# A change to a kernel

A Trainium2 kernel in raw Bass. Each change is traced through the code before it is run; then its result is given, and at the end why.

## The inputs

From the reference program:

~~~python
D_MODEL = 1024
BATCH = 1
SEQ = 256
DEPTH = 2
DEC_BATCH = 8
DEC_SEQ = 8
PAST_LEN = 2048
PAGE_SIZE = 128
D_MIX = D_MODEL
D_A = D_MIX // 2
N_A = 64
H_A = D_A // N_A
D_B = D_MIX - D_A
H_B = 4
DK_B = D_B // H_B
R_W = 64
R_A = 64
R_G = 128
RWKV_COLS = 3 * D_A + R_W + R_A + R_G
MLSTM_COLS = 4 * D_B + 2 * H_B
IN_COLS = RWKV_COLS + MLSTM_COLS
RWKV_SPLITS = [D_A, 2 * D_A, 3 * D_A, 3 * D_A + R_W, 3 * D_A + R_W + R_A]
MLSTM_SPLITS = [2 * D_B, 3 * D_B, 4 * D_B, 4 * D_B + H_B]
CONV_W = 4
CHUNK = 64
D_FF = 2816
ALPHA = (2.0 * DEPTH) ** 0.25
BETA = (8.0 * DEPTH) ** -0.25
LN_EPS = 1e-5
GN_EPS = 64e-5
MH_EPS = 1e-6
kernel_name = 'hymba_rwkv7_mlstm_macaron_deepnorm_step'
~~~

The reference program's inputs, by name, type and shape:

~~~text
x_prompt: float32 [1, 256, 1024]
x_sample: float32 [8, 8, 1024]
state_shift: float32 [2, 8, 1792]
state_wkv: float32 [2, 8, 8, 64, 64]
state_conv: float32 [2, 8, 3, 1024]
state_C: float32 [2, 8, 4, 128, 128]
state_n: float32 [2, 8, 4, 128]
state_m: float32 [2, 8, 4]
ffn1_wg: float32 [2, 1024, 2816]
ffn1_wu: float32 [2, 1024, 2816]
ffn1_wd: float32 [2, 2816, 1024]
ln1_g: float32 [2, 1024]
ln1_b: float32 [2, 1024]
w_in: float32 [2, 1024, 3848]
mu_shift: float32 [2, 1792]
w0: float32 [2, 512]
w2: float32 [2, 64, 512]
a0: float32 [2, 512]
a2: float32 [2, 64, 512]
g2: float32 [2, 128, 512]
k_k: float32 [2, 512]
k_a: float32 [2, 512]
r_k: float32 [2, 8, 64]
gn_g: float32 [2, 512]
gn_b: float32 [2, 512]
conv_w: float32 [2, 4, 1024]
conv_b: float32 [2, 1024]
i_bias: float32 [2, 4]
f_bias: float32 [2, 4]
mh_g: float32 [2, 512]
w_out: float32 [2, 1024, 1024]
ln2_g: float32 [2, 1024]
ln2_b: float32 [2, 1024]
ffn2_wg: float32 [2, 1024, 2816]
ffn2_wu: float32 [2, 1024, 2816]
ffn2_wd: float32 [2, 2816, 1024]
ln3_g: float32 [2, 1024]
ln3_b: float32 [2, 1024]
~~~

## The kernel

This version passes the check below. Parts that the changes do not touch are left out, as marked.

~~~python
import math
from contextlib import ExitStack
import concourse.bass as bass
from concourse import mybir
ALU = mybir.AluOpType
ACT = mybir.ActivationFunctionType
F32 = mybir.dt.float32
F32R = mybir.dt.float32r
AX_X = mybir.AxisListType.X
P = 128
NEG = -1e30
E_HALF = math.exp(-0.5)
class Signal:
    def __init__(self, sem, n, head=0):
        self.sem, self.n, self.head = sem, n, head
    def by(self, L, k):
        return L * self.n + (self.head + k)
def hymba_kernel(nc, I, O):
    DEPTH, DM, FF = I["ffn1_wg"].shape
    TP = I["x_prompt"].shape[1]
    SB, ST, _ = I["x_sample"].shape
    TS = SB * ST
    T = TP + TS
    HA, NA = I["state_wkv"].shape[2:4]
    HB, DK = I["state_C"].shape[2:4]
# ... lines 26 to 35 left out
    NPC = TP // CH
    NCH = NPC + 1
    NJ = DA // P
    NRW = 3 * NJ + 2
    NQK = 2 * DB // P
# ... lines 41 to 44 left out
    SEG = LEAD + ST
    S0C = LEAD + TP
    W = S0C + SB * SEG
    NTT = 3
    TT = [(0, P), (P, P), (2 * P, TS)]
    assert T == 320 and TP == 2 * P and NA == CH == TS and 2 * NA == P == DK and RW == CH and KT == 8 and ST == 8
# ... lines 51 to 61 left out
    MT = (*(("v", h) for h in range(HB)), ("o", 0), ("o", 1), *(("qk", n) for n in range(NQK)), ("o", 2), ("o", 3))
    MCOL = {"qk": 0, "v": NQK, "o": NQK + HB}
# ... lines 64 to 66 left out
    with ExitStack() as ctx:
# ... lines 68 to 75 left out
        ring = sb("ring", [P, 2 * RS * KT * P])
# ... lines 77 to 83 left out
        spare = sb("spare", [P, 2 * KT * T])
# ... lines 85 to 97 left out
        segneg = sb("segneg", [HB, TS])
# ... lines 99 to 116 left out
        scratch = sb("scratch", [P, SCW])
        OPEN = 2 * NFF * T
        def area(at, *dims, rows=P, of=scratch):
            n = math.prod(dims)
            assert at + n <= of.shape[1], (at, dims)
            v = of[0:rows, at:at + n]
            if len(dims) == 1:
                return v
            names = " ".join(f"d{i}" for i in range(len(dims)))
            return v.rearrange(f"p ({names}) -> p {names}", **{f"d{i}": d for i, d in enumerate(dims)})
# ... lines 127 to 138 left out
        xrows = area(OPEN, NTT, DM)
        last_rows = area(0, 2, DM, of=spare)
        token_var, token_sd, token_root, token_shift = (area(17408 + 8 * i, NTT) for i in range(4))
        token_parts = area(17440, NTT, 2, 6)
        token_stats = area(17480, NTT, 2)
        zflat = z[:, :, :].rearrange("p a b -> p (a b)")
        gatew = area(OPEN + 2 * P, KT, CH // 2)
        gate_parts = area(0, T, of=zflat)
# ... lines 147 to 153 left out
        cols = area(3952, NTT, 5, HB)
# ... lines 155 to 169 left out
        qk = area(12744, NQK, T)
# ... lines 171 to 173 left out
        e2 = area(4 * T, NJ, T, of=zflat)
        pq_wide = area(16584, NQK - 1, W)
        pq_last = area(0, 1, W, of=zflat)
        pq = [pq_wide[:, n, :] for n in range(NQK - 1)] + [pq_last[:, 0, :]]
        NCQ = 3
        cq = [area((1 + i) * W, W, of=zflat) for i in range(NCQ)]
        scores = area(21064, NCH, NJ, 2, 2, CH)
        uv = area(16584, NCH, NJ, 2, CH)
        bkh = area(0, NJ, NCH, 2, CH, of=spare)
        ati = area(2560, NCH, NJ, CH, of=spare)
        t1 = area(2560 + NCH * NJ * CH, NCH, NJ, CH, of=spare)
# ... lines 185 to 193 left out
        sdec = area(9736, NJ, NA)
        rsb = area(9992, NJ, NA)
        ysq = area(10248, NJ, NA)
        rsb_s = area(20168, NJ, NA)
        ctail = area(9224, 2, P, rows=5 * END_BLOCK)
# ... lines 199 to 204 stand in the diff
        wkv_rows = area(6144, SB, NJ // 2, P, of=ring)
        C0 = raw[:, :, :].rearrange("p h (b e) -> p h b e", b=SB)
        OWN = SB // 2 * ST
        qm = area(15304, HB, SB * (OWN + ST))
# ... lines 209 to 215 stand in the diff
        def by_head(t):
            return [t[..., q * NA:(q + 1) * NA] for q in range(2)]
        bktm = [by_head(area(2560, SB, P, of=spare)), [area(20424, SB, NA), area(4314, SB, NA)],
                by_head(area(0, SB, P, of=spare)), by_head(area(15304, SB, P))]
        wkv_out = area(5384, SB, NJ, NA)
# ... lines 221 to 223 left out
        bank = [ctx.enter_context(nc.psum_tensor(f"bank{i}", [P, 512], F32)) for i in range(8)]
# ... lines 225 to 230 left out
        rows_in = [signal(f"rows_in{n}", 0, 16) for n in range(NTT)]
# ... lines 232 to 288 left out
        cols_turned = signal("cols_turned", 1)
        cols_ready = signal("cols_ready", 1)
        kv_turned = signal("kv_turned", 2 * NTT)
        kv_ready = signal("kv_ready", 2 * NTT)
        og_ready = signal("og_ready", 1)
        tile_mm = signal("tile_mm", NTT)
        wlog_ready = signal("wlog_ready", NTT)
        wexp_ready = signal("wexp_ready", NTT)
        tile_w = signal("tile_w", NTT)
        num_mm = signal("num_mm", NTT)
        num_ready = signal("num_ready", NTT)
        caug_ready = signal("caug_ready", 2)
# ... lines 301 to 305 left out
        hmean_ready = signal("hmean_ready", 2)
        hsq_ready = signal("hsq_ready", 2)
        hvar_ready = signal("hvar_ready", 2)
        hsd_ready = signal("hsd_ready", 2)
        h_ready = signal("h_ready", 2)
        vmask_ready = signal("vmask_ready", HB // 2)
        left_mm = signal("left_mm", 13)
        left_done = signal("left_done", 13)
# ... lines 314 to 319 left out
        NLV = [6] * NPC + [3]
        NSTEP = sum(NLV)
        t1_mm = signal("t1_mm", NSTEP - NCH)
        t1_ready = signal("t1_ready", NSTEP)
        x_mm = signal("x_mm", NSTEP)
        x_copied = signal("x_copied", NSTEP)
        side_mm = signal("side_mm", 19)
        side_copied = signal("side_copied", 19 - (NCH + 1) // 2)
# ... lines 328 to 364 left out
        y_out = signal("y_out", 0, 32 * NTT)
# ... lines 366 to 369 left out
        def seqs(ap):
            s = ap.shape
            names = " ".join(f"q{i}" for i in range(len(s) - 1))
            return ap.rearrange(f"{names} (b t) -> {names} b t", t=ST)
# ... lines 374 to 390 left out
        def heads4(b, at=0):
# ... lines 392 to 435 left out
        def gate_columns(pe, L):
# ... lines 437 to 440 left out
            for n in range(NTT):
# ... lines 442 to 446 left out
            for h in range(0, HB, 2):
                own = (2 * 5 + 1) * HB + h
                last = pe.matmul(bank[4][PART[1], own:own + 1], row[:, 2, 2 * P:T], sel[:, h + 1, 0:1],
                                 start=True, stop=True)
            last.then_inc(cols_turned.sem, 1)
        def keys_of_tile(pe, L, n):
# ... lines 453 to 456 left out
            for h in range(HB):
                last = turn(pe, bank[4 + n][0:rows, h * DK:(h + 1) * DK], qk[:, HB + h, at:at + rows])
                if n == 2 and h % 2 == 0:
                    last = turn(pe, bank[4 + n][PART[1], h * DK:(h + 1) * DK], qk[:, HB + h + 1, at:at + rows])
# ... lines 461 to 471 left out
            last.then_inc(kv_turned.sem, 1)
        def tile_scores(pe, L, n):
            at, rows, _ = tile_views(n)
            if n == 0:
# ... lines 476 to 483 stand in the diff
                        pe.transpose(bank[b][:, h * rows:(h + 1) * rows],
                                     cols[0:rows, n, i, h:h + 1].broadcast_to([rows, P]), ident[0:rows, 0:rows])
            for h in range(HB):
# ... lines 487 to 492 stand in the diff
        def add_of(h):
            b, at = (6, h) if h < 3 else (5, 1)
            return bank[b][:, at * (DK + 1):(at + 1) * (DK + 1)]
        def tile_values(pe, L, n):
# ... lines 497 to 503 stand in the diff
                    pe.matmul(num_of(h, rows), qh[:, h, 0:rows], Caug[:, h, :], start=False, stop=True)
            for h in range(HB):
                last = pe.matmul(add_of(h), kt[0:rows, n, h, :], va[0:rows, n, h, :], start=True, stop=True)
            last.then_inc(num_mm.sem, 1)
        def samples_at(h):
            return slice(h // 2 * (DK + 1), h // 2 * (DK + 1) + DK)
# ... lines 510 to 516 stand in the diff
                last.then_inc(inter_mm.sem, 1)
            pe.wait_ge(qm_ready.sem, qm_ready.by(L, h + 2))
            for b in range(SB // 2):
                for q in range(2):
                    for half in range(2):
                        at = half * (SB // 2) * (OWN + ST) + b * OWN
                        pe.matmul(bank[4][(2 * q + half) * OWN:(2 * q + half + 1) * OWN, samples_at(h)],
                                  qm[:, h + q, at:at + OWN], C0[:, h + q, half * (SB // 2) + b, :],
                                  start=(b == 0), stop=False, skip_group_check=True)
            for q, part in enumerate(PART):
                last = pe.matmul(bank[4][part, h // 2 * (DK + 1):(h // 2 + 1) * (DK + 1)], wexp[0:TS, h + q, 0:TS],
# ... lines 528 to 541 stand in the diff
            if kind == "C":
                g, half, q = i // 4, i // 2 % 2, i % 2
                pe.wait_ge(vmask_ready.sem, vmask_ready.by(L, g + 1))
# ... lines 545 to 551 stand in the diff
            elif kind == "N":
                for h in range(HB):
                    last = pe.matmul(b[:, h * SB:(h + 1) * SB], kt[0:TS, 2, h, :], bmask[0:TS, :],
                                     start=True, stop=True)
            else:
                pe.wait_ge(left_done.sem, left_done.by(L, u))
                last = turn(pe, b[0:HB + SB * HB, 0:P], nout[:, :])
# ... lines 559 to 565 stand in the diff
            return k - (NCH + 1) // 2 if k >= KEYS else 1 + max(0, k - VALUES) // 2
        def side_bank(k):
            return bank[5] if VALUES <= k < KEYS and (k - VALUES) % 2 else bank[7]
        def side(pe, L, k):
            if k == 0:
                pe.wait_ge(kv_ready.sem, kv_ready.by(L, 4))
            elif VALUES + 2 <= k <= KEYS and (k - VALUES) % 2 == 0:
                pe.wait_ge(tokens_copied.sem, tokens_copied.by(L, (k - VALUES) // 2))
            elif k == KEYS:
                pe.wait_ge(tokens_copied.sem, tokens_copied.by(L, (NCH + 1) // 2))
            elif k == VALUES + 1:
                pe.wait_ge(kv_ready.sem, kv_ready.by(L, 2 * NTT))
            else:
                pe.wait_ge(side_copied.sem, side_copied.by(L, copied_by_scalar(k)))
# ... lines 580 to 582 left out
            elif k < KEYS:
# ... lines 584 to 589 left out
            elif k < RVS:
                if k == KEYS:
                    pe.wait_ge(bkh_ready.sem, bkh_ready.by(L, 1))
                for j in range(NJ):
                    last = pe.transpose(b[:, j * P:(j + 1) * P],
                                        bkh[:, j, k - KEYS, :, :].rearrange("p s t -> p (s t)"), ident[:, :])
            elif k < ENDS:
                for n, c in enumerate(RV[k - RVS]):
# ... lines 598 to 629 left out
        def product(pe, L, n):
            lv, c = LEVELS[n]
            pe.wait_ge(x_copied.sem, x_copied.by(L, max(LEVELS.index((lv - 1, c)) + 1, NCH - 1)))
# ... lines 633 to 674 left out
        def samples_memory_products(pe, L, j):
            if j == 0:
                pe.wait_ge(side_copied.sem, side_copied.by(L, copied_by_scalar(NSIDE)))
            sums = bank[3][:, :].rearrange("p (j s t) -> p j s t", j=NJ, s=2)
            for b in range(SB):
                for q, part in enumerate(PART):
                    last = pe.matmul(sums[part, j, :, b * ST:(b + 1) * ST], s0[part, b, j, :],
                                     ar[part, j, NPC, :, b * ST:(b + 1) * ST], start=True, stop=True)
# ... lines 683 to 707 left out
        def samples_memory_after(pe, L, i):
            j = MEMORIES[i]
            if i == 0:
                pe.wait_ge(left_done.sem, left_done.by(L, NLEFT))
# ... lines 712 to 720 left out
        def recurrence(pe, L):
            for c in range(NPC):
                if c == 0:
                    pe.wait_ge(x_copied.sem, x_copied.by(L, NSTEP))
                    pe.wait_ge(side_copied.sem, side_copied.by(L, copied_by_scalar(ENDS)))
# ... lines 726 to 791 left out
        def tensor_mixers(pe, L):
# ... lines 793 to 803 left out
            tile_scores(pe, L, 0)
            pe.wait_ge(score_ready.sem, score_ready.by(L, 2 * NCH))
            for n in range(NSTEP):
# ... lines 807 to 810 left out
                    if n > NCH:
                        grow(pe, L, n - 1)
                if n in SIDE_AT:
                    side(pe, L, SIDE_AT.index(n))
# ... lines 815 to 821 stand in the diff
                    if LEFT_AT[u] == n:
# ... lines 823 to 832 stand in the diff
            if t == 0:
                act.wait_ge(vec_ready.sem, vec_ready.by(L, 1))
            b, mu = bank[t % RS], vec[:, V_MU + n:V_MU + n + 1]
            act.activation(tails[:, :, n], b[:, TP - 1:T:ST], ACT.Copy)
            act.activation(rm[:, n, 1:TP], b[:, 0:TP - 1], ACT.Identity, scale=mu)
            act.activation(seqs(rm[:, n, TP:T])[:, :, 1:ST], seqs(b[:, TP:T])[:, :, 0:ST - 1], ACT.Identity,
                           scale=mu).then_inc(prev_ready.sem, 1)
        def mlstm_tile_out(act, L, t):
# ... lines 841 to 847 left out
            else:
                act.activation(pq[n][:, LEAD:S0C], b[:, 0:TP], ACT.Copy)
                act.activation(hist(pq[n])[:, :, LEAD:SEG], seqs(b[:, TP:T]), ACT.Copy)
                last = act.activation(ends[:, :, :, n], b[:, TP - ST:T].rearrange("p (s t) -> p s t", t=ST)[
                    :, :, ST - LEAD:ST], ACT.Copy)
            last.then_inc(out_ready.sem, 1)
        def silu_of(act, L, n):
            act.wait_ge(conv_ready.sem, conv_ready.by(L, n + 1))
            c = cq[n % NCQ]
            act.activation(qk[:, n, 0:TP], c[:, 0:TP], ACT.Silu)
            act.activation(seqs(qk[:, n, TP:T]), hist(c)[:, :, 0:ST], ACT.Silu).then_inc(qk_ready.sem, 1)
# ... lines 859 to 877 left out
        def first_exponents(act, L):
            act.preload_act_table_set("natural_log_exp_and_others")
            act.wait_ge(absf_ready.sem, absf_ready.by(L, 1))
            act.activation(row[:, 2, :], row[:, 2, :], ACT.Exp, scale=-1.0)
            act.wait_ge(cum_ready.sem, cum_ready.by(L, 1))
            act.activation(e1[:, :, :], cum[:, :, :], ACT.Exp, scale=-E_HALF).then_inc(exp_ready.sem, 1)
        def logarithms(act, L):
# ... lines 885 to 889 left out
            act.activation(kksq[:, :, :], kksq[:, :, :], ACT.Exp, scale=-0.5).then_inc(kk_norm.sem, 1)
        def second_exponents(act, L):
            act.wait_ge(cumx_ready.sem, cumx_ready.by(L, 1))
            act.activation(e2[:, :, :], e2[:, :, :], ACT.Exp, scale=-E_HALF).then_inc(exp_ready.sem, 1)
            act.activation(lw[:, :, :], cum[:, :, :], ACT.Exp, scale=E_HALF).then_inc(exp_ready.sem, 1)
        def copy_gate_columns(act, L):
            act.wait_ge(cols_turned.sem, cols_turned.by(L, 1))
            act.activation(n0[:, :, :], bank[4][:, 64:64 + SB * HB].rearrange("p (b h) -> p b h", b=SB), ACT.Copy)
            for n in range(NTT):
# ... lines 899 to 901 left out
                act.activation(cols[0:rows, n, 0:2, :], src[:, 0:2, :], ACT.Exp)
                act.activation(cols[0:rows, n, 2:kept, :], src[:, 2:kept, :], ACT.Copy)
            own = (2 * 5 + 1) * HB
            last = act.activation(cols[PART[1], 2, 1, 0:HB:2], bank[4][PART[1], own:own + HB:2], ACT.Exp)
# ... lines 906 to 917 left out
        def copy_values(act, L, n):
            rows = TT[n][1]
            act.wait_ge(kv_turned.sem, kv_turned.by(L, NTT + n + 1))
# ... lines 921 to 930 left out
        def output_gains(act, L, first, last):
            for h in range(first, last):
                gained = act.activation(og[:, h, :], og[:, h, :], ACT.Identity, scale=vec[:, V_MH + h:V_MH + h + 1])
            if last == HB:
# ... lines 935 to 948 stand in the diff
                        "p (h d) -> p h d", h=2), ACT.Copy)
                last.then_inc(num_ready.sem, 1)
                return
            act.activation(num[0:rows, n, 0:3, :], bank[4][0:rows, 0:3 * (DK + 1)].rearrange("p (h d) -> p h d", h=3),
                           ACT.Copy)
# ... lines 954 to 966 stand in the diff
                hsd_ready.sem, 1)
        def copy_side(act, L, k):
            act.wait_ge(side_mm.sem, side_mm.by(L, k + 1))
            b = side_bank(k)
            if k < VALUES:
                last = act.activation(tail[:, :], b[0:(SB + 1) * NRW, 0:P], ACT.Copy)
            elif k < KEYS:
# ... lines 974 to 976 left out
            elif k < RVS:
                last = act.activation(bkt[k - KEYS][:, :, :, :].rearrange("p j q n -> p (j q n)"), b[:, :], ACT.Copy)
            elif k < ENDS:
                chunks_ = RV[k - RVS]
                last = act.activation(yr[:, slot(chunks_[0]):slot(chunks_[-1]) + 1, :, :].rearrange(
                    "p c j v -> p (c j v)"), b[:, 0:len(chunks_) * NJ * NA], ACT.Copy)
            elif k < MEMS:
                for i, (s0_, s1_) in enumerate(END_ROWS):
                    rows = slice(0, (s1_ - s0_) * END_BLOCK)
# ... lines 986 to 991 stand in the diff
        def copy_growth(act, L, n):
            lv, c = LEVELS[n]
            act.wait_ge(x_mm.sem, x_mm.by(L, n + 1))
            for q in range(2):
# ... lines 996 to 1015 left out
        def scalar_recurrence(act, L, split_hi):
            for c in range(NPC):
# ... lines 1018 to 1034 left out
                if c == 0:
                    act.wait_ge(left_done.sem, left_done.by(L, NLEFT))
# ... lines 1037 to 1055 left out
        def scalar_mixers(act, L, split_hi):
            act.drain()
            output_gains(act, L, 0, 2)
            for n in range(NTT):
                copy_keys(act, L, n)
            for n in range(NTT):
                copy_values(act, L, n)
                if n == 0:
                    output_gains(act, L, 2, HB)
            act.preload_act_table_set("natural_log_exp_and_others")
            for n in range(NSTEP):
                if n < NCH:
                    copy_growth(act, L, n)
# ... lines 1069 to 1090 stand in the diff
            return t.rearrange("p j (c t) -> p j c t", t=CH)
        def col(at, j):
            return vec[:, at + j:at + j + 1]
        def level_mask(lv):
            return bcast(lvmask[:, lv, :].rearrange("p (o t) -> p o t", o=1), 1, NJ)
        def presets(dve, L):
# ... lines 1097 to 1100 left out
            dve.tensor_tensor(rm[:, :, TP:T:ST], bank[6][:, 0:NRW * SB].rearrange("p (b n) -> p n b", b=SB),
# ... lines 1102 to 1120 left out
        def gate_sums(dve, L):
# ... lines 1122 to 1132 left out
            dve.tensor_copy(row[:, 2, TP:T], g_[:, TP:T])
            dve.drain()
            tt(lim[:, 0:1], b_[:, P - 1:P], m_[:, P - 1:P], ALU.add)
            tt(row[:, 2, TP:T:ST], g_[:, TP:T:ST], lim[:, 8:8 + SB], ALU.max)
            dve.drain()
            dve.tensor_tensor_scan(m_[:, P:TP], ones[0:HB, :], g_[:, P:TP], lim[:, 0:1], ALU.mult, ALU.max)
            dve.tensor_tensor_scan(m_[:, TP:T], segneg[:, :], row[:, 2, TP:T], 0.0, ALU.add, ALU.max)
            dve.drain()
            tt(lim[:, 1:2], b_[:, TP - 1:TP], m_[:, TP - 1:TP], ALU.add)
            tt(lim[:, 16:16 + SB], b_[:, TP + ST - 1:T:ST], m_[:, TP + ST - 1:T:ST], ALU.add)
            ts(row[:, 5, :], m_, -1.0, None, ALU.mult)
            ts(row[:, 6, P:TP], m_[:, P:TP], -1.0, lim[:, 0:1], ALU.mult, ALU.add)
            per_seq = lambda ap: bcast(ap.rearrange("h (b t) -> h b t", t=1), 2, ST)
            tt(seqs(row[:, 6, TP:T]), per_seq(lim[:, 8:8 + SB]), seqs(m_[:, TP:T]), ALU.subtract)
# ... lines 1147 to 1149 left out
            stt(out=seqs(row[:, 2, TP:T]), in0=seqs(g_[:, TP:T]), scalar=LOG_KSCALE,
                in1=per_seq(m_[:, TP + ST - 1:T:ST]), op0=ALU.add, op1=ALU.subtract).then_inc(rows_ready.sem, 1)
# ... lines 1152 to 1174 left out
        def decayed_queries(dve, L):
            dve.wait_ge(exp_ready.sem, exp_ready.by(L, 1))
            dve.tensor_tensor(ar[:, :, :, 1, :], chunks(rm[:, 0:NJ, :]), chunks(e1[:, :, :]), ALU.mult)
            dve.tensor_copy(dlast[:, :, 0:NPC], e1[:, :, CH - 1:TP:CH])
            dve.tensor_copy(dlast[:, :, NPC:NPC + SB], e1[:, :, TP + ST - 1:T:ST]).then_inc(dlast_ready.sem, 1)
# ... lines 1180 to 1214 left out
        def conv(dve, L, n):
# ... lines 1216 to 1222 left out
                if j:
                    dve.drain()
                    last = dve.scalar_tensor_tensor(out=out, in0=src, scalar=w, in1=out, op0=ALU.mult, op1=ALU.add)
                else:
                    dve.tensor_scalar(out, src, w, vec[:, V_CB + n:V_CB + n + 1], ALU.mult, ALU.add)
# ... lines 1228 to 1234 stand in the diff
                                                op0=ALU.add, op1=ALU.add)
# ... lines 1236 to 1249 stand in the diff
            if n == 2:
                dve.wait_ge(qm_zero.sem, qm_zero.by(L, 1))
# ... lines 1252 to 1258 stand in the diff
                else:
                    last = dve.scalar_tensor_tensor(out=Caug[:, h, :], in0=Caug[:, h, :],
                                                    scalar=rexp[:, h * P + P - 1:h * P + P], in1=add_of(h),
                                                    op0=ALU.mult, op1=ALU.add)
            last.then_inc(caug_ready.sem, 1)
        def inter_sums(dve, L):
            dve.wait_ge(inter_mm.sem, inter_mm.by(L, 1))
            sel_b = bcast(bmask[0:TS, :].rearrange("p (o b) -> p o b", o=1), 1, HB)
            dve.tensor_tensor(inter[0:TS, 0:HB * SB].rearrange("p (h b) -> p h b", h=HB),
                              bank[6][0:TS, 0:HB * SB].rearrange("p (h b) -> p h b", h=HB), sel_b,
                              ALU.mult).then_inc(inter_read.sem, 1)
            dve.drain()
            dve.tensor_reduce(inter[0:TS, 32:36], inter[0:TS, 0:HB * SB].rearrange("p (h b) -> p h b", h=HB), AX_X,
                              ALU.add)
        def head_views(g):
            rows, at, tiles = ((P, 0, slice(0, 2)), (TS, 48, slice(2, 3)))[g]
            n = HB * (2 - g)
            stat = lambda i: small[0:rows, at + 8 * i:at + 8 * i + n]
            heads = num[0:rows, tiles, :, :].rearrange("p n h d -> p (n h) d")
            wide = lambda s: bcast(s.rearrange("p (h o) -> p h o", o=1), 2, DK)
            return rows, tiles, n, stat, heads, wide
# ... lines 1280 to 1287 stand in the diff
            stt(out=stat(0), in0=den, scalar=-1.0, in1=den, op0=ALU.mult, op1=ALU.max)
            dve.tensor_reduce(stat(1), heads[:, :, 0:DK], AX_X, ALU.add)
            dve.drain()
            by_tile = stat(0).rearrange("p (n h) -> p n h", h=HB)
            tt(by_tile, by_tile, cols[0:rows, tiles, 0, :], ALU.max)
            ts(stat(1), stat(1), 1.0 / DK, None, ALU.mult)
            dve.drain()
            dve.reciprocal(stat(0), stat(0))
            tt(heads[:, :, 0:DK], heads[:, :, 0:DK], wide(stat(1)), ALU.subtract).then_inc(hmean_ready.sem, 1)
            dve.drain()
        def head_spreads(dve, L, g):
# ... lines 1299 to 1305 stand in the diff
            dve.drain()
            tt(stat(2), stat(2), stat(0), ALU.mult)
            dve.drain()
# ... lines 1309 to 1315 stand in the diff
            dve.drain()
            dve.tensor_tensor(heads[:, :, 0:DK], heads[:, :, 0:DK], wide(stat(3)), ALU.mult).then_inc(h_ready.sem, 1)
        def left_over_done(dve, L, u):
            kind, i = LEFT[u]
            b = bank[4 + u % 3]
            dve.wait_ge(left_mm.sem, left_mm.by(L, u + 1))
            if kind == "C":
                h, half = 2 * (i // 4) + i % 2, i // 2 % 2
# ... lines 1324 to 1341 stand in the diff
            else:
                last = dve.tensor_copy(nrow[:, :], b[0:HB + SB * HB, 0:P])
            last.then_inc(left_done.sem, 1)
        def mix_lo(dve, L, j):
# ... lines 1346 to 1439 left out
        def vector_mixers(dve, L, split_lo):
# ... lines 1441 to 1454 left out
                    tt(t1[:, c - 1, :, :], ati[:, c - 1, :, :], level_mask(0), ALU.mult).then_inc(t1_ready.sem, 1)
            tile_logs(dve, L, 0)
            for c in range(0, NCH - 1, 2):
                copy_tokens(dve, L, c)
# ... lines 1459 to 1471 stand in the diff
                    own_queries(dve, L, 2)
                    own_queries(dve, L, 3)
# ... lines 1474 to 1496 stand in the diff
            pool.affine_select(out=ident[:, :], in_=ident[:, :], compare_op=ALU.not_equal, fill=1.0, base=0,
                               pattern=[[-1, P]], channel_multiplier=1)
            pool.drain()
            pool.nop().then_inc(ident_ready.sem, 1)
        def make_constants(pool):
# ... lines 1502 to 1518 left out
            for q in range(2):
# ... lines 1520 to 1533 left out
                sel_(out=bm, in_=bm, compare_op=ALU.is_ge, fill=0.0, base=0, pattern=[[-ST, SB]],
                     channel_multiplier=1)
            for q in range(2):
                part = slice(q * CH, (q + 1) * CH)
                bm = bmask[part, :]
                sel_(out=bm, in_=bm, compare_op=ALU.is_ge, fill=0.0, base=ST - 1, pattern=[[ST, SB]],
                     channel_multiplier=-1)
                for incl in range(2):
                    m = seqs(scmask[part, 1, incl, :])
                    sel_(out=m, in_=m, compare_op=ALU.is_ge, fill=0.0, base=0, pattern=[[-ST, SB], [0, ST]],
# ... lines 1544 to 1552 left out
            m = negmask[0:TS, 1, 0:TS]
            sel_(out=m, in_=m, compare_op=ALU.is_ge, fill=NEG, base=0, pattern=[[1, TS]], channel_multiplier=-1)
# ... lines 1555 to 1558 left out
            ms(keep64[:, 0:TP:CH], 0.0)
            ms(keep64[:, TP:T:ST], 0.0)
            ms(keep128[:, 0:TP:P], 0.0)
            ms(keep128[:, TP:T:ST], 0.0)
            ms(segneg[:, 0:TS:ST], NEG)
# ... lines 1564 to 1570 left out
            m = seqs(negmask[0:TS, 1, 0:TS])
            sel_(out=m, in_=m, compare_op=ALU.is_ge, fill=NEG, base=0, pattern=[[-ST, SB], [0, ST]],
# ... lines 1573 to 1618 left out
        def masked_values(pool, L, g):
            values = va[:, 2, 2 * g, 0:DK].rearrange("t (o e) -> t o e", o=1)
            own = bmask[:, :].rearrange("t (b o) -> t b o", o=1)
            pool.tensor_tensor(vmask[g], bcast(values, 1, SB), bcast(own, 2, DK),
                               ALU.mult).then_inc(vmask_ready.sem, 1)
        def memory_term(pool, L, j):
            own = bcast(bmask[:, :].rearrange("p (b o) -> p b o", o=1), 2, NA)
            for q in range(2):
                src = bcast(bkt[NPC][:, j, q:q + 1, :], 1, SB)
                last = pool.tensor_tensor(bktm[j][q], src, own, ALU.mult)
            last.then_inc(memory_terms.sem, 1)
        def pool_mixers(pool, L):
# ... lines 1631 to 1651 left out
            for s in range(2):
# ... lines 1653 to 1657 left out
                                   ALU.mult)
                for q, part in enumerate(PART):
                    last = pool.tensor_tensor(
                        seqs(bkh[part, :, NPC, s, :]), seqs(bk[part, :, NPC, s ^ q, :]),
                        bcast(dlast[part, :, NPC:NPC + SB].rearrange("p j (c o) -> p j c o", o=1), 3, ST), ALU.mult)
# ... lines 1663 to 1668 stand in the diff
            carry(pool)
            for a, part in enumerate(PART):
                for q in range(2):
# ... lines 1672 to 1694 stand in the diff
            pool.wait_ge(left_done.sem, left_done.by(L, NLEFT))
            carry(pool)
            dma(lay(O["p_C"]).rearrange("l b h d e -> d (l b h) e"), Caug[:, :, 0:DK]).then_inc(n_out.sem, 16)
            dma(lay(O["p_n"]).rearrange("l b h d -> (l b h) d"), nrow[0:HB, :]).then_inc(n_out.sem, 16)
            dma(lay(O["s_n"]).rearrange("l b h d -> (l b h) d"), nrow[HB:HB + SB * HB, :]).then_inc(n_out.sem, 16)
# ... lines 1700 to 1741 left out
        def _(sp):
# ... lines 1743 to 1746 left out
            for L in range(DEPTH):
# ... lines 1748 to 1781 left out
                for h in range(HB):
                    sp.dma_start(C0[:, h, :, :], lay(I["state_C"])[:, :, h, :, :].rearrange(
                        "l b d e -> d (l b) e")).then_inc(c0_in.sem, 16)
                sp.wait_ge(side_copied.sem, side_copied.by(L, VALUES))
# ... lines 1786 to 1789 left out
                sp.wait_ge(side_copied.sem, side_copied.by(L, copied_by_scalar(MEMS)))
# ... lines 1791 to 1795 left out
                for h in range(HB):
                    sp.wait_ge(left_done.sem, left_done.by(L, LEFT.index(("C", 4 * (h // 2) + 2 + h % 2)) + 1))
                    sp.dma_start(lay(O["s_C"])[:, :, h, :, :].rearrange("l b d e -> d (l b) e"),
                                 C0[:, h, :, :]).then_inc(c_out.sem, 16)
# ... lines 1800 to 1802 left out
            for c, (n, half) in enumerate(END_TILES):
# ... lines 1804 to 1807 left out
                rows = slice(0, P) if n < 2 else slice(P - TS, P)
                sp.dma_start(out, xrows[rows, n, cols_]).then_inc(y_out.sem, 16)
            sp.wait_ge(y_out.sem, 16 * 2 * NTT)
# ... lines 1811 to 1816 left out
        def _(pe):
            pe.wait_ge(ident_ready.sem, 1)
            for n, (at, rows) in enumerate(TT):
                pe.wait_ge(rows_in[n].sem, 16)
                for k in range(KT):
                    mm = pe.transpose(bank[k][:, at:at + rows], xrows[0:rows, n, k * P:(k + 1) * P],
                                      ident[0:rows, 0:rows])
                    if n == NTT - 1:
# ... lines 1825 to 1831 left out
            for L in range(DEPTH):
# ... lines 1833 to 1929 left out
                def ffn(base, f, which):
# ... lines 1931 to 1984 left out
                    for n, (k0, rows, o0, _) in enumerate(LAST_DOWN):
                        pe.wait_ge(lo_ready.sem, lo_ready.by(L, first + NDN + n + 1))
                        if n == NDN - 1:
# ... lines 1988 to 1990 left out
                            elif L == DEPTH - 1:
                                pe.wait_ge(z_ready.sem, ALL_Z - 2)
                                for c in range(NTT):
                                    turned(c, 0, range(4))
                                for c in range(NTT):
# ... lines 1996 to 2053 left out
            for c in range(NTT):
                turned(c, 1, range(2, 4))
        @block.scalar
        def _(act):
            act.wait_ge(ident_ready.sem, 1)
            act.activation(early, ident[0:1, 0:1], ACT.Copy)
            for L in range(DEPTH):
# ... lines 2061 to 2078 left out
                def root_of_variance(which, rstd):
# ... lines 2080 to 2085 left out
                    act.activation(rstd, rstd, ACT.Exp, scale=-0.5).then_inc(rstd_ready.sem, 1)
# ... lines 2087 to 2230 left out
            for n, half in END_TILES:
                act.wait_ge(end_turned.sem, NTT * half + n + 1)
# ... lines 2233 to 2235 left out
        def _(dve):
            dve.nop().then_inc(up_done.sem, 2)
            dve.nop().then_inc(hl_done.sem, 2)
            def token_halves(half):
                for c in range(NTT):
                    dve.wait_ge(end_turned.sem, NTT * half + c + 1)
# ... lines 2242 to 2460 left out
            for n in range(NTT):
# ... lines 2462 to 2543 left out
~~~

## The check

Each version is built for the chip and then run in the instruction-level simulator with its race detector on. The run must end, and the outputs must be finite and agree with the reference within bounds. A version can fail by a data race, a semaphore race, a deadlock, NaN or inf, wrong values, a read of memory that it has not written, or a refusal by the build. The simulator fills memory that was never written with NaN and refuses most reads of bytes that still belong to an earlier tile.

## Change 1, to the kernel above

~~~diff
--- before.py
+++ after.py
@@ -199,6 +199,7 @@
         kt = area(0, NTT, HB, DK, of=ring)
         va = area(1536, NTT, HB, DK + 1, of=ring)
         rexp = area(3084, HB * P, of=ring)
+        rexp_s = area(5656, HB * TS, of=ring)
         wexp = area(3596, HB, P, of=ring)
         num = area(4108, NTT, HB, DK + 1, of=ring)
         tail = area(6144, P, rows=(SB + 1) * NRW, of=ring)
@@ -209,7 +210,7 @@
         qh = area(20424, HB, P)
         inter = area(27720, 36)
         hsq = area(0, 2 * HB * DK, of=spare)
-        vmask = [area(1536, SB, DK, of=spare), area(15304, SB, DK)]
+        vmask = [area(9480, SB, DK), area(15304, SB, DK)]
         s0 = area(12744, SB, NJ, NA)
         s0sum = area(14792, NJ, 2, TS)
         decay = area(10504, SB, NJ, NA)
@@ -476,8 +477,10 @@
                 pe.wait_ge(kv_ready.sem, kv_ready.by(L, 5))
                 pe.wait_ge(cols_ready.sem, cols_ready.by(L, 1))
             else:
-                pe.wait_ge(num_ready.sem, num_ready.by(L, n))
-                pe.wait_ge(caug_ready.sem, caug_ready.by(L, n))
+                pe.wait_ge(num_ready.sem, num_ready.by(L, TURN[n]))
+                pe.wait_ge(caug_ready.sem, caug_ready.by(L, 1))
+                if n == 1:
+                    pe.wait_ge(left_done.sem, left_done.by(L, 2 * HB))
             for i, b in ((3, 4), (4, 5)):
                 if n or i == 3:
                     for h in range(HB):
@@ -487,6 +490,7 @@
                 last = pe.matmul(bank[6][0:rows, h * rows:(h + 1) * rows], qk[:, HB + h, at:at + rows],
                                  qk[:, h, at:at + rows], start=True, stop=True)
             last.then_inc(tile_mm.sem, 1)
+        TURN = (0, 2, 1)
         def num_of(h, rows):
             b, at = (4, h) if h < 3 else (5, 0)
             return bank[b][0:rows, at * (DK + 1):(at + 1) * (DK + 1)]
@@ -497,7 +501,7 @@
             at, rows, _ = tile_views(n)
             if n == 0:
                 pe.wait_ge(side_copied.sem, side_copied.by(L, copied_by_scalar(KEYS)))
-            pe.wait_ge(tile_w.sem, tile_w.by(L, n + 1))
+            pe.wait_ge(tile_w.sem, tile_w.by(L, TURN[n] + 1))
             for h in range(HB):
                 pe.matmul(num_of(h, rows), wexp[0:rows, h, 0:rows], va[0:rows, n, h, :], start=True, stop=(n == 0))
                 if n == 1:
@@ -510,7 +514,7 @@
         def samples_of_heads(pe, L, h):
             if h == 0:
                 pe.wait_ge(c0_in.sem, c0_in.by(L, 64))
-                pe.wait_ge(tile_w.sem, tile_w.by(L, NTT))
+                pe.wait_ge(tile_w.sem, tile_w.by(L, TURN[2] + 1))
                 for g in range(HB):
                     last = pe.matmul(bank[6][0:TS, g * SB:(g + 1) * SB], qh[:, g, 0:TS], n0[:, :, g],
                                      start=True, stop=True)
@@ -528,14 +532,13 @@
                                  va[0:TS, 2, h + q, :], start=False, stop=True, skip_group_check=True)
             if h + 2 == HB:
                 last.then_inc(num_mm.sem, 1)
-        LEFT = (("C", 0), ("C", 1), ("C", 2), ("C", 3), ("H", 0), ("H", 1), ("C", 4), ("C", 5), ("C", 6), ("C", 7),
-                ("H", 2), ("N", 0), ("T", 0))
+        LEFT = (*(("C", i) for i in range(2 * HB)), ("H", 2), ("H", 0), ("H", 1), ("N", 0), ("T", 0))
         NLEFT = len(LEFT)
         def left_over(pe, L, u):
             kind, i = LEFT[u]
             b = bank[4 + u % 3]
             if u == 0:
-                pe.wait_ge(num_ready.sem, num_ready.by(L, NTT))
+                pe.wait_ge(num_ready.sem, num_ready.by(L, TURN[2] + 1))
                 pe.wait_ge(inter_read.sem, inter_read.by(L, 1))
             if u >= 3:
                 pe.wait_ge(left_done.sem, left_done.by(L, u - 2))
@@ -545,7 +548,9 @@
                 last = pe.matmul(b[:, :], kt[PART[q], 2, 2 * g, :], vmask[g][PART[q], 4 * half:4 * half + 4, :],
                                  start=True, stop=True)
             elif kind == "H":
-                pe.wait_ge(h_ready.sem, h_ready.by(L, 1 if i < 2 else 2))
+                pe.wait_ge(h_ready.sem, h_ready.by(L, 2 if i < 2 else 1))
+                if i == 2:
+                    pe.wait_ge(caug_ready.sem, caug_ready.by(L, 2))
                 rows = TT[i][1]
                 for h in range(HB):
                     last = turn(pe, b[:, h * rows:(h + 1) * rows], num[0:rows, i, h, 0:DK])
@@ -559,7 +564,7 @@
             last.then_inc(left_mm.sem, 1)
         VALUES, KEYS, RVS, ENDS, MEMS = 1, 1 + NCH, 1 + 2 * NCH, 4 + 2 * NCH, 5 + 2 * NCH
         NSIDE = MEMS + SB // 2
-        SIDE_AT = [*range(KEYS), 9, 10, 11, 13, 14, 15, 16, 17, 19, 20, 21, 23, 24]
+        SIDE_AT = [*range(KEYS), 9, 10, 11, 13, 14, 15, 16, 17, 19, 21, 22, 23, 24]
         assert len(SIDE_AT) == NSIDE
         RV = ((0, 1), (2, 3), (NPC,))
         def copied_by_scalar(k):
@@ -815,7 +820,7 @@
                 if n in NUM_AT:
                     tile_values(pe, L, NUM_AT.index(n))
                 if n in SCORES_AT:
-                    tile_scores(pe, L, 1 + SCORES_AT.index(n))
+                    tile_scores(pe, L, TURN[1 + SCORES_AT.index(n)])
                 if n in HEAD_AT:
                     samples_of_heads(pe, L, 2 * HEAD_AT.index(n))
                 for u in range(NLEFT):
@@ -823,10 +828,10 @@
                         left_over(pe, L, u)
             grow(pe, L, NSTEP - 1)
             recurrence(pe, L)
-        NUM_AT = (7, 12)
-        SCORES_AT = (9, 14)
-        HEAD_AT = (17, 18)
-        LEFT_AT = (20, 20, 21, 21, 22, 22, 23, 23, 24, 24, 25, 26, NSTEP)
+        NUM_AT = (7, 21)
+        SCORES_AT = (9, 18)
+        HEAD_AT = (12, 13)
+        LEFT_AT = (14, 14, 15, 15, 16, 16, 17, 17, 23, 25, 25, 26, NSTEP)
         def rwkv_tile_previous(act, L, t):
             n = RT[t]
             act.wait_ge(used.sem, used.by(L, WI + t + 1))
@@ -935,14 +940,14 @@
                 gained.then_inc(og_ready.sem, 1)
         def tile_weights(act, L, n):
             rows = TT[n][1]
-            act.wait_ge(tile_mm.sem, tile_mm.by(L, n + 1))
+            act.wait_ge(tile_mm.sem, tile_mm.by(L, TURN[n] + 1))
             if n:
-                act.activation(rexp[:, 0:HB * rows], bank[5][:, 0:HB * rows], ACT.Exp)
-            act.wait_ge(wlog_ready.sem, wlog_ready.by(L, n + 1))
+                act.activation((rexp if n == 1 else rexp_s)[:, 0:HB * rows], bank[5][:, 0:HB * rows], ACT.Exp)
+            act.wait_ge(wlog_ready.sem, wlog_ready.by(L, TURN[n] + 1))
             act.activation(wexp[0:rows, :, 0:rows], wexp[0:rows, :, 0:rows], ACT.Exp).then_inc(wexp_ready.sem, 1)
         def copy_nums(act, L, n):
             rows = TT[n][1]
-            act.wait_ge(num_mm.sem, num_mm.by(L, n + 1))
+            act.wait_ge(num_mm.sem, num_mm.by(L, TURN[n] + 1))
             if n == 2:
                 for q, part in enumerate(PART):
                     last = act.activation(num[0:TS, n, q:HB:2, :], bank[4][part, 0:2 * (DK + 1)].rearrange(
@@ -954,13 +959,13 @@
             act.activation(num[0:rows, n, 3, :], bank[5][0:rows, 0:DK + 1], ACT.Copy).then_inc(num_ready.sem, 1)
         def head_squares(act, L, g):
             rows, tiles, n, stat, heads, wide = head_views(g)
-            act.wait_ge(hmean_ready.sem, hmean_ready.by(L, g + 1))
-            if g == 0:
+            act.wait_ge(hmean_ready.sem, hmean_ready.by(L, 2 - g))
+            if g:
                 act.wait_ge(side_copied.sem, side_copied.by(L, copied_by_scalar(RVS)))
             act.activation(hsq[0:rows, 0:n * DK].rearrange("p (h d) -> p h d", d=DK), heads[:, :, 0:DK],
                            ACT.Square).then_inc(hsq_ready.sem, 1)
         def head_roots(act, L, g):
-            act.wait_ge(hvar_ready.sem, hvar_ready.by(L, g + 1))
+            act.wait_ge(hvar_ready.sem, hvar_ready.by(L, 2 - g))
             rows, at = ((P, 0), (TS, 48))[g]
             n = HB * (2 - g)
             act.activation(small[0:rows, at + 24:at + 24 + n], small[0:rows, at + 16:at + 16 + n], ACT.Sqrt).then_inc(
@@ -986,6 +991,8 @@
                     last = act.activation(ctail[rows, i, :], b[rows, i * P:(i + 1) * P], ACT.Copy)
             else:
                 i = k - MEMS
+                if i == 0:
+                    act.wait_ge(tile_w.sem, tile_w.by(L, NTT))
                 last = act.activation(s0[:, 2 * i:2 * i + 2, :, :].rearrange("p b j v -> p (b j v)"), b[:, :],
                                       ACT.Copy)
             last.then_inc(side_copied.sem, 1)
@@ -1069,22 +1076,22 @@
                 if n in SIDE_AT and SIDE_AT.index(n) not in range(VALUES, KEYS, 2):
                     copy_side(act, L, SIDE_AT.index(n))
                 if n in WEIGHTS_AT:
-                    tile_weights(act, L, WEIGHTS_AT.index(n))
+                    tile_weights(act, L, TURN[WEIGHTS_AT.index(n)])
                 if n >= NCH:
                     copy_growth(act, L, n)
                 if n in NUMS_OUT_AT:
-                    copy_nums(act, L, NUMS_OUT_AT.index(n))
+                    copy_nums(act, L, TURN[NUMS_OUT_AT.index(n)])
                 if n in SQUARES_AT:
-                    head_squares(act, L, SQUARES_AT.index(n))
-                if n == SQUARES_AT[0] + 1:
+                    head_squares(act, L, 1 - SQUARES_AT.index(n))
+                if n == WEIGHTS_AT[2] + 1:
                     act.preload_act_table_set("sqrt_and_others")
                 if n in ROOTS_AT:
-                    head_roots(act, L, ROOTS_AT.index(n))
+                    head_roots(act, L, 1 - ROOTS_AT.index(n))
             scalar_recurrence(act, L, split_hi)
-        WEIGHTS_AT = (4, 9, 14)
-        NUMS_OUT_AT = (7, 12, 19)
-        SQUARES_AT = (17, 20)
-        ROOTS_AT = (19, 22)
+        WEIGHTS_AT = (4, 9, 18)
+        NUMS_OUT_AT = (7, 13, 21)
+        SQUARES_AT = (15, 22)
+        ROOTS_AT = (20, 23)
         def flat(t):
             return t.rearrange("p j t -> p (j t)")
         def chunks(t):
@@ -1228,7 +1235,7 @@
             last.then_inc(conv_ready.sem, 1)
         def tile_logs(dve, L, n):
             rows, kind = tile_views(n)[1:]
-            dve.wait_ge(tile_mm.sem, tile_mm.by(L, n + 1))
+            dve.wait_ge(tile_mm.sem, tile_mm.by(L, TURN[n] + 1))
             for h in range(HB):
                 last = dve.scalar_tensor_tensor(out=wexp[0:rows, h, 0:rows], in0=bank[4][0:rows, h * rows:(h + 1) * rows],
                                                 scalar=cols[0:rows, n, 2, h:h + 1], in1=negmask[0:rows, kind, 0:rows],
@@ -1236,14 +1243,15 @@
             last.then_inc(wlog_ready.sem, 1)
         def own_queries(dve, L, h):
             own = qm[:, h, :].rearrange("p (b s) -> p b s", b=SB)[:, :, 0:ST]
-            dve.tensor_tensor(own, seqs(qk[:, h, TP:T]), seqs(rexp[:, h * TS:(h + 1) * TS]),
+            dve.tensor_tensor(own, seqs(qk[:, h, TP:T]), seqs(rexp_s[:, h * TS:(h + 1) * TS]),
                               ALU.mult).then_inc(qm_ready.sem, 1)
         def tile_products(dve, L, n):
             at, rows, _ = tile_views(n)
-            dve.wait_ge(wexp_ready.sem, wexp_ready.by(L, n + 1))
+            dve.wait_ge(wexp_ready.sem, wexp_ready.by(L, TURN[n] + 1))
             if n:
                 dve.tensor_tensor(qh[:, :, 0:rows], qk[:, 0:HB, at:at + rows],
-                                  rexp[:, 0:HB * rows].rearrange("p (h t) -> p h t", h=HB), ALU.mult)
+                                  (rexp if n == 1 else rexp_s)[:, 0:HB * rows].rearrange("p (h t) -> p h t", h=HB),
+                                  ALU.mult)
             dve.scalar_tensor_tensor(
                 out=wexp[0:rows, :, 0:rows], in0=bank[6][0:rows, 0:HB * rows].rearrange("p (h t) -> p h t", h=HB),
                 scalar=KSCALE, in1=wexp[0:rows, :, 0:rows], op0=ALU.mult, op1=ALU.mult).then_inc(tile_w.sem, 1)
@@ -1252,7 +1260,7 @@
                 own_queries(dve, L, 0)
                 own_queries(dve, L, 1)
         def memory_added(dve, L, n):
-            dve.wait_ge(num_ready.sem, num_ready.by(L, n + 1))
+            dve.wait_ge(num_ready.sem, num_ready.by(L, TURN[n] + 1))
             for h in range(HB):
                 if n == 0:
                     last = dve.tensor_copy(Caug[:, h, :], add_of(h))
@@ -1280,8 +1288,9 @@
         def head_means(dve, L, g):
             rows, tiles, n, stat, heads, wide = head_views(g)
             tt, stt, ts = dve.tensor_tensor, dve.scalar_tensor_tensor, dve.tensor_scalar
-            dve.wait_ge(num_ready.sem, num_ready.by(L, 2 + g))
+            dve.wait_ge(num_ready.sem, num_ready.by(L, NTT - g))
             if g:
+                dve.drain()
                 tt(num[0:TS, 2, :, DK], num[0:TS, 2, :, DK], inter[0:TS, 32:36], ALU.add)
                 dve.drain()
             den = heads[:, :, DK]
@@ -1299,7 +1308,7 @@
             rows, tiles, n, stat, heads, wide = head_views(g)
             tt, stt = dve.tensor_tensor, dve.scalar_tensor_tensor
             squares_ = hsq[0:rows, 0:n * DK].rearrange("p (h d) -> p h d", d=DK)
-            dve.wait_ge(hsq_ready.sem, hsq_ready.by(L, g + 1))
+            dve.wait_ge(hsq_ready.sem, hsq_ready.by(L, 2 - g))
             dve.tensor_reduce(stat(2), squares_, AX_X, ALU.add)
             dve.drain()
             stt(out=stat(2), in0=stat(2), scalar=1.0 / DK, in1=stat(0), op0=ALU.mult, op1=ALU.mult)
@@ -1309,7 +1318,7 @@
             dve.tensor_scalar(stat(2), stat(2), MH_EPS, None, ALU.add).then_inc(hvar_ready.sem, 1)
         def head_scaled(dve, L, g):
             rows, tiles, n, stat, heads, wide = head_views(g)
-            dve.wait_ge(hsd_ready.sem, hsd_ready.by(L, g + 1))
+            dve.wait_ge(hsd_ready.sem, hsd_ready.by(L, 2 - g))
             dve.reciprocal(stat(3), stat(3))
             dve.drain()
             dve.tensor_tensor(stat(3), stat(3), stat(0), ALU.mult)
@@ -1324,18 +1333,18 @@
                 for k in range(4):
                     s = 4 * half + k
                     at = h * TS + s * ST + ST - 1
-                    last = dve.scalar_tensor_tensor(out=C0[:, h, s, :], in0=C0[:, h, s, :], scalar=rexp[:, at:at + 1],
+                    last = dve.scalar_tensor_tensor(out=C0[:, h, s, :], in0=C0[:, h, s, :], scalar=rexp_s[:, at:at + 1],
                                                     in1=b[:, k * DK:(k + 1) * DK], op0=ALU.mult, op1=ALU.add)
             elif kind == "H":
                 at, rows = TT[i]
-                if i == 0:
+                if i == 2:
                     dve.wait_ge(og_ready.sem, og_ready.by(L, 1))
                 last = dve.tensor_tensor(og[:, :, at:at + rows], b[:, 0:HB * rows].rearrange("p (h t) -> p h t", h=HB),
                                          og[:, :, at:at + rows], ALU.mult)
             elif kind == "N":
                 dve.tensor_copy(nout[:, 0:HB], Caug[:, :, DK])
                 nb = nout[:, HB:HB + SB * HB].rearrange("p (b h) -> p b h", b=SB)
-                dec = rexp[:, 0:HB * TS].rearrange("p (h b t) -> p b h t", h=HB, t=ST)[:, :, :, ST - 1]
+                dec = rexp_s[:, 0:HB * TS].rearrange("p (h b t) -> p b h t", h=HB, t=ST)[:, :, :, ST - 1]
                 dve.tensor_tensor(nb, n0[:, :, :], dec, ALU.mult)
                 dve.drain()
                 last = dve.tensor_tensor(nb, nb, b[:, 0:HB * SB].rearrange("p (h b) -> p b h", h=HB), ALU.add)
@@ -1459,13 +1468,13 @@
             for n in range(NCH, NSTEP):
                 lv, c = LEVELS[n]
                 if n in LOGS_AT:
-                    tile_logs(dve, L, 1 + LOGS_AT.index(n))
+                    tile_logs(dve, L, TURN[1 + LOGS_AT.index(n)])
                 dve.wait_ge(t1_mm.sem, t1_mm.by(L, n - NCH + 1))
                 tt(t1[:, c, :, :], heads4(bank[n % 2]), level_mask(lv), ALU.mult).then_inc(t1_ready.sem, 1)
                 if n == NCH:
                     copy_tokens(dve, L, NCH - 1)
                 if n in PRODUCTS_AT:
-                    tile_products(dve, L, PRODUCTS_AT.index(n))
+                    tile_products(dve, L, TURN[PRODUCTS_AT.index(n)])
                 if n in ADDED_AT:
                     memory_added(dve, L, ADDED_AT.index(n))
                 if n == QUERIES_AT:
@@ -1474,23 +1483,23 @@
                 if n == INTER_AT:
                     inter_sums(dve, L)
                 if n in MEANS_AT:
-                    head_means(dve, L, MEANS_AT.index(n))
+                    head_means(dve, L, 1 - MEANS_AT.index(n))
                 if n in SPREADS_AT:
-                    head_spreads(dve, L, SPREADS_AT.index(n))
+                    head_spreads(dve, L, 1 - SPREADS_AT.index(n))
                 if n in SCALED_AT:
-                    head_scaled(dve, L, SCALED_AT.index(n))
+                    head_scaled(dve, L, 1 - SCALED_AT.index(n))
                 for u in range(NLEFT):
                     if LEFT_AT[u] == n:
                         left_over_done(dve, L, u)
             vector_recurrence(dve, L, split_lo)
-        LOGS_AT = (10, 15)
-        PRODUCTS_AT = (6, 11, 16)
-        ADDED_AT = (8, 13)
-        QUERIES_AT = 17
-        INTER_AT = 17
-        MEANS_AT = (17, 20)
-        SPREADS_AT = (19, 21)
-        SCALED_AT = (20, 23)
+        LOGS_AT = (10, 19)
+        PRODUCTS_AT = (6, 11, 20)
+        ADDED_AT = (8, 22)
+        QUERIES_AT = 12
+        INTER_AT = 13
+        MEANS_AT = (15, 22)
+        SPREADS_AT = (16, 23)
+        SCALED_AT = (21, 24)
         def make_identity(pool):
             pool.memset(ident[:, :], 0.0)
             pool.drain()
@@ -1663,6 +1672,7 @@
             last.then_inc(bkh_ready.sem, 1)
             pool.drain()
             pool.wait_ge(kv_ready.sem, kv_ready.by(L, 2 * NTT))
+            masked_values(pool, L, 0)
             pool.memset(qm[:, :, :], 0.0).then_inc(qm_zero.sem, 1)
             pool.drain()
             pool.wait_ge(tail_out.sem, tail_out.by(L, 32))
@@ -1672,23 +1682,20 @@
                     src = lay(I["state_wkv"]).rearrange("l b (j h) v k -> v (l b j) h k", h=4)
                     dma(wkv_rows[part, :, :, q * NA:(q + 1) * NA].rearrange("p b j k -> p (b j) k"),
                         src[:, :, 2 * a + q, :]).then_inc(wkv_in.sem, 16)
-            pool.wait_ge(tile_mm.sem, tile_mm.by(L, NTT))
+            pool.wait_ge(cols_turned.sem, cols_turned.by(L, 1))
             for j in range(NJ):
                 pool.tensor_tensor(decay[:, :, j, :], bcast(id64[:, :].rearrange("p (o t) -> p o t", o=1), 1, SB),
                                    bcast(dlast[:, j, NPC:NPC + SB].rearrange("p (b o) -> p b o", o=1), 2, NA),
                                    ALU.mult)
             pool.drain()
-            pool.wait_ge(side_copied.sem, side_copied.by(L, copied_by_scalar(RVS)))
-            masked_values(pool, L, 0)
-            pool.wait_ge(num_mm.sem, num_mm.by(L, NTT))
+            pool.wait_ge(num_mm.sem, num_mm.by(L, TURN[2] + 1))
             masked_values(pool, L, 1)
             pool.drain()
             pool.wait_ge(side_copied.sem, side_copied.by(L, copied_by_scalar(MEMS)))
-            pool.wait_ge(hvar_ready.sem, hvar_ready.by(L, 1))
+            pool.wait_ge(hvar_ready.sem, hvar_ready.by(L, 2))
             memory_term(pool, L, 1)
-            pool.wait_ge(left_mm.sem, left_mm.by(L, 10))
+            pool.wait_ge(left_mm.sem, left_mm.by(L, 2 * HB))
             memory_term(pool, L, 3)
-            pool.wait_ge(hvar_ready.sem, hvar_ready.by(L, 2))
             memory_term(pool, L, 2)
             pool.wait_ge(x_copied.sem, x_copied.by(L, NSTEP))
             memory_term(pool, L, 0)
~~~

### Trace

**Step 1. The hunks in order.**
- `rexp_s` is added at ring 5656, 256 words. `vmask[0]` moves from spare 1536 to scratch 9480.
- `TURN = (0, 2, 1)`: the tiles run 0, 2, 1. Waits on `num_ready`, `tile_w`, `tile_mm`, `wlog_ready`, `wexp_ready` and `num_mm` are re-indexed. `tile_scores` of tile 1 adds a wait for `left_done` 8.
- `LEFT` becomes C0..C7, H2, H0, H1, N, T. The H waits swap and H2 adds `caug_ready` 2.
- `SIDE_AT` and the `*_AT` schedules move, and the PE `HEAD_AT` becomes (12, 13).
- ScalarE: `rexp_s`, group order 1 then 0, a `tile_w` wait before `s0`, and a moved sqrt preload.
- VectorE: the same renames, plus one drain in `head_means`.
- Pool: `masked_values(0)` is earlier, decay waits for `cols_turned`, and the `memory_term` waits change.

**Step 2. Space.** `num` is 3·4·129 = 1548 words from 4108, so it ends at 5656. `rexp_s` covers 5656..5912 and `tail` starts at 6144. `vmask[0]` is 8·128 = 1024 words, 9480..10504. `ctail` ends at 9224+256 = 9480 and `decay` starts at 10504. The neighbours touch without overlap. `sdec`, `rsb` and `ysq` lie inside 9480..10504, but their names belong to the recurrence, after the C products have read the mask. The pre-mixer tenants of 9480..10504 are in left-out lines.

**Step 3. Counts.** NPC=4, NCH=5, NSTEP=27, VALUES=1, KEYS=6, RVS=11, ENDS=14, MEMS=15, NSIDE=19. `SIDE_AT` has 6+13 = 19 entries, and k=14 runs at 19, k=15 at 21. `LEFT` has 8+1+2+1+1 = 13 entries, matching 13 in `LEFT_AT` and in `left_mm`. TURN is its own inverse, so `TURN[tile]+1` is the tile's turn: 1, 3, 2 for tiles 0, 1, 2.

**Step 4. Tile 2 on its new turn.** PE at 9 runs `tile_scores(2)`, which waits `num_ready` 1 and `caug_ready` 1, so banks 4, 5 and 6 from tile 0 have been read. ScalarE at 9 exponentiates bank 5 into `rexp_s`, then waits `wlog_ready` 2. VectorE supplies that at 10, before its wait for the t1 product of 10. VectorE at 11 waits `wexp_ready` 2, makes `qh` and the weights, raises `tile_w` to 2, waits `qm_zero`, and does queries 0 and 1. Queries 2 and 3 follow at 12. PE at 12 and 13 waits `tile_w` 2, `qm_ready` 2 and then 4. Every count is met by work reachable without the waiter.

Can C0 arrive in time? SP issues its loads before its wait for `side_copied` VALUES, so the earlier use is not blocked by a later event in printed lines.

**Step 5. Numerators and C products.** `num_mm` is 2 after the second head pair. ScalarE at 13 does growth(13), which needs PE's `grow(13)` in iteration 14. PE issues that before the left-overs of 14, so C0's wait for `num_ready` 2 closes. C0 uses bank 4 (copied), C1 bank 5 (`rexp_s` read), and C2 bank 6 (`inter_read`). From u=3 on, `left_done` u-2 guards bank reuse. PE at 17 has u=7 waiting `left_done` 5, from VectorE at 16 after `head_spreads(1)`. That waits `hsq_ready` 1 from ScalarE at 15, after growth(15), whose product PE issued early in 16. The chain has no cycle.

**Step 6. Tile 1 last.** PE at 18 waits `left_done` 8, so C6 on bank 4 and C7 on bank 5 are read, as is C5 on bank 6. ScalarE at 18 writes `rexp` and waits `wlog_ready` 3 from VectorE at 19, the same one-step offset as 9/10. VectorE rewrites `wexp` after `tile_mm` 3. That follows `num_ready` 2, so the sample products have read `wexp` and `qh`. Products run at 20, `tile_values(1)` at 21, `copy_nums(1)` at 21, and `memory_added(1)` at 22 under `num_ready` 3.

Would saving sample decays in the old buffer have lost them? C updates and N now name `rexp_s`. The Caug update still reads `rexp[:, h*P+P-1]`, tile 1's values.

**Step 7. Does `s0` destroy `qk`?** `s0` is 12744..14792 and `qk` is 12744..15304. Tile 1 reads `qk` at PE 18 and VectorE 20. The first `s0` copy is k=15 at 21 and now waits `tile_w` NTT, raised by the `tile_products(1)` instruction that follows the `qh` product. Is the earlier product's read of `qk` finished at that point? VectorE is strict FIFO, and this is the same single-increment form that guards `qh` for PE. `s0sum` needs PE products that follow all side copies. No overlap in time appears.

**Step 8. Norm statistics.** `head_means(1)` at 15 waits `num_ready` 2. The Trainium skill's VectorE page warns that a same-engine read-after-write needs more than program order. The added `dve.drain()` separates the `inter` reduction from its reader. `hsq` overlays `bkh`. ScalarE waits `side_copied` 8, meaning sides 0..10 are copied, so all key transposes are over. Group 0 rewrites `hsq` at 22 after `hmean_ready` 2, which follows `head_spreads(1)` and its drains. Roots at 20 and 23 feed scaling at 21 and 24. The Exp of tile 1 at 18 precedes the sqrt preload at 19.

**Step 9. H, N, T.** H2 at 23 waits `h_ready` 1 and `caug_ready` 2, so bank 6's added memories are read. H0 and H1 at 25 use banks 4 and 5, both free since `num_ready` 3, and wait `h_ready` 2 (VectorE 24, from ScalarE 23 and PE's `grow(23)` in 24). N at 26 uses bank 6 and waits `left_done` 9. `og_ready` moved with the first H done, i=2. No wait looks ahead to its own consumer.

**Step 10. Pool.** `masked_values(0)` reads `va` after `kv_ready` 6. The old wait for RVS guarded `bkh` under the former mask, now not overlapped. Decay has no increment of its own, but the drain and `vmask_ready` 2 follow it, and PE waits that count before C4, well before the recurrence. `masked_values(1)` overwrites `qm` at 15304 under `num_mm` 2, when all `qm` reads are done.

`memory_term(1)` overwrites `qh` under `hvar_ready` 2, which follows `num_ready` 3. Term 3 waits `left_mm` 8, so `vmask[1]` is read. Term 2 overwrites `hsq` after `hvar_ready` 2, after the last reduction. Pool has no wait that depends on its later terms.

Decay's weaker wait rests on which pre-mixer buffers lay at 10504..12552; those lines are left out.

**Step 11. Ring lifetime.** `rexp_s` is read until N's VectorE work, `left_done` 12, while its 1024-word ring slot otherwise holds `num`, last read by H1. The line that refills that slot is left out, so it cannot be judged. SP's C output uses `LEFT.index`, so it follows the new order.

**Step 12. Weighing.** The printed lines show no cycle, uncovered bank, stale operand or wrong index. The riskiest new access is `s0` over `qk`, closed by `act.wait_ge(tile_w.sem, tile_w.by(L, NTT))`. What remains is a possible race on unseen tenants: scratch 9480..12552 written earlier, or a ring refill over `rexp_s`. The forecast is a pass.

Verdict before the run: it passes the check (chance of passing: 77 in 100).

### Result

The version passed the check. It also gave the right result on a Trainium2 chip.

## Why change 1 passed

A near version failed with a data race:

~~~text
RaceCondition: Single-core race (core 0)
READ(scratch) without proper synchronization with prior op WRITE(scratch) which is DVE instruction #342, but this READ is only synchronized with DVE instructions through #341.
Prior Instruction I-12160 : DVE TensorReduce out=[dt.float32@scratch_set+27752:[[27760, 64], [1, 4]]] in=[dt.float32@scratch_set+27720:[[27760, 64], [8, 4], [1, 8]]] op=AluOpType.add axis=AxisListType.X 
Current Instruction I-12176 : DVE TensorTensor wait:S[num_ready]>=2 out=[dt.float32@ring_set+5268:[[8192, 64], [129, 4]]] in=[dt.float32@ring_set+5268:[[8192, 64], [129, 4]], dt.float32@scratch_set+27752:[[27760, 64], [1, 4]]] op=AluOpType.add 
~~~

From that version to this one:

~~~diff
--- before.py
+++ after.py
@@ -1291,4 +1291,5 @@
             dve.wait_ge(num_ready.sem, num_ready.by(L, NTT - g))
             if g:
+                dve.drain()
                 tt(num[0:TS, 2, :, DK], num[0:TS, 2, :, DK], inter[0:TS, 32:36], ALU.add)
                 dve.drain()
~~~

The easiest place to break is the small result of `inter_sums`. It ends with a `tensor_reduce` into `inter[0:TS, 32:36]`, and `head_means` for group 1 adds those four columns to the denominators.

In the earlier kernel `INTER_AT = 17` and `MEANS_AT = (17, 20)` ran group 0 in between, and its drains ordered the reduction before group 1. The change sets `INTER_AT = 13` and `MEANS_AT = (15, 22)` and runs group 1 first. The VectorE work left between them, the level-mask products and the first two C updates, has no drain. The wait `dve.wait_ge(num_ready.sem, num_ready.by(L, NTT - g))` counts ScalarE copies, and no wait behind those copies covers the reduction, so it does not cover that VectorE write.

The near version lacks only the new `dve.drain()` under `if g:`. Its message names the pair: the TensorReduce writing scratch from 27752, and the TensorTensor waiting `num_ready` >= 2 that reads the same four words, synchronized only through #341 where #342 was needed. The drain adds that ordering.

The rule applied here is the checker's. The skill's VectorE page gives a related hazard: it measured stale reads between two consecutive VectorE instructions with no semaphore between them, and says that one intervening VectorE instruction removes them. Several instructions stand between this pair, so the page does not show that a chip would read stale words here. The near version on a chip is not run.

The trace in hindsight. The forecast was right. Step 8 decided it: it names the reduction, its reader and the added drain, though step 12 ranks `s0` over `qk` as the riskiest access instead.

Step 9 is false in "both free since `num_ready` 3". Bank 4 is, but `add_of(3)` lies in bank 5 and `memory_added` reads it later, so bank 5 is free only at `caug_ready` 2. H2's wait for that count, earlier on PE, covers H1.

Steps 2, 10 and 11 rested on left-out lines: earlier tenants of scratch 9480 to 12552, and the refill of the ring words under `rexp_s`. The pass settles these for the checker, showing no race there; for the chip it shows one right result.

To carry over. When a schedule moves a VectorE reduction and its VectorE reader, or swaps the groups between them, check that a drain or a wait on the reduction still stands between the two; a wait on another engine's count does not order them unless that count is raised behind a wait that covers the reduction.
